# A change to a kernel

A Trainium2 kernel in raw Bass. Each change is traced through the code before it is run; then its result is given, and at the end why.

## The inputs

From the reference program:

~~~python
D_MODEL = 1024
BATCH = 1
SEQ = 512
DEPTH = 1
D_MIX = D_MODEL
HEAD_DIM = 64
ATTN_WIDTH = D_MIX // 2
CONV_WIDTH = D_MIX - ATTN_WIDTH
N_HEADS = ATTN_WIDTH // HEAD_DIM
N_KV_HEADS = 2
GQA_GROUP = N_HEADS // N_KV_HEADS
KV_WIDTH = N_KV_HEADS * HEAD_DIM
N_CONV_GROUPS = CONV_WIDTH // HEAD_DIM
WINDOW = 128
CONV_K = 3
IN_WIDTH = ATTN_WIDTH + 2 * KV_WIDTH + 3 * CONV_WIDTH
N_KEYS = 128
N_EXPERTS = N_KEYS * N_KEYS
PEER_HEADS = 8
PEER_TOPK = 16
D_KEY = 256
D_HALF = D_KEY // 2
PEER_CHUNK = 128
EPS = 1e-6
NEG = -1e30
DEPTH_2 = 2
N_MIXERS = 2
MLA_HEADS = 8
MLA_Q_LORA = 256
MLA_KV_LORA = 256
MLA_NOPE = 128
MLA_ROPE = 64
MLA_V = 128
ROPE_THETA = 10000.0
Q_BLOCK = 128
HGRN_HEADS = 8
HGRN_DK = D_MODEL // HGRN_HEADS
HGRN_DV = D_MODEL // HGRN_HEADS
HGRN_CHUNK = 64
D_FF = ((8 * D_MODEL // 3 + 255) // 256) * 256
D_PLE = 256
LN_EPS = 1e-5
RMS_EPS = 1e-6
DEEPNORM_ALPHA = (2 * DEPTH_2) ** 0.25
DEEPNORM_BETA = (8 * DEPTH_2) ** -0.25
_drawn_inputs = setup_inputs
def setup_inputs(seed=0):
    out = dict(first_inputs(seed))
    for name, value in second_inputs(seed + 1).items():
        if name != "x":
            out[name + "_2"] = value
    return out
def setup_inputs(seed=0):
    import zlib
    import numpy as np
    out = dict(_drawn_inputs(seed))
    spreads = {}
    factors = {'norm1_g': 3.454,
     'b_in': 3.007,
     'attn_sinks': 8.0,
     'attn_out_g': 5.021,
     'conv_out_g': 5.349,
     'b_out': 4.044,
     'norm2_g': 4.016,
     'final_g': 3.237,
     'mla_q_norm_2': 8.0,
     'mla_kv_norm_2': 8.0,
     'hgrn_lb_logits_2': 8.0,
     'hgrn_out_norm_2': 5.839}
    for name, (base, spread) in spreads.items():
        noise = np.random.default_rng([zlib.crc32(name.encode()), seed]).standard_normal(out[name].shape)
        drawn = base * np.exp(spread * noise) if base else spread * noise
        out[name] = __import__('jax').numpy.asarray(drawn.astype(out[name].dtype))
    for name, factor in factors.items():
        out[name] = (out[name] * factor).astype(out[name].dtype)
    return out
~~~

## The kernel

This version passes the check below. Parts that the changes do not touch are left out, as marked.

~~~python
import numpy as np
import concourse.bass as bass
from concourse import mybir
from contextlib import ExitStack
F32 = mybir.dt.float32
F32R = mybir.dt.float32r
U32 = mybir.dt.uint32
I32 = mybir.dt.int32
ALU = mybir.AluOpType
ACT = mybir.ActivationFunctionType
AX = mybir.AxisListType.X
PLANES = 74
P = 128
T = 512
D = 1024
KC = D // P
TB = T // P
RING = 4
SPLIT = 2
BLOCKS = 8
HEADS = 8
# ... lines 22 to 28 left out
FF = 22
ALPHA = (2 * 2) ** 0.25
NEG = -1e30
LOWEST = -3e38
CH = 64
# ... lines 34 to 40 stand in the diff
    PARTS += [(f"ffn_in{_i}", 2 * FF), (f"ffn_down{_i}", 24), (f"ple_gate{_i}", 8), (f"ple_proj{_i}", 2)]
FIRST = {}
NTILES = 0
for _name, _n in PARTS:
# ... lines 45 to 51 stand in the diff
_p = 0
for _name, _n in PRODUCTS:
    PROD[_name] = _p
    _p += _n
# ... lines 56 to 61 stand in the diff
for _name, _n in NORMS:
    NSQ[_name] = _s0
    _s0 += _n
SPLITS = [("norm1", 8), ("mix", 8), ("norm2", 8), ("x_mla", 8), ("cq", 2), ("ckv", 2), ("o_mla", 8), ("mix0", 8),
          ("ff0", FF), ("ffn0", 8), ("p0", 2), ("x_hgrn", 8), ("o_hgrn", 8), ("mix1", 8), ("ff1", FF), ("ffn1", 8),
          ("p1", 2)]
SPL = {}
_n0 = 0
for _name, _n in SPLITS:
    SPL[_name] = _n0
    _n0 += _n
PARTS_AT = dict(mixed=(32, 36), norm1=(0, 8), mix=(0, 8), norm2=(0, 8), x_mla=(0, 8),
                cq=(32, 36), ckv=(34, 38),
# ... lines 75 to 81 stand in the diff
COL = {}
_c = 0
for _name, _n in COLS:
    COL[_name] = _c
# ... lines 86 to 89 left out
def build(nc, stream, ada_w, x_in, params, positions, ple_in, out, gate_map, gelu_map):
    with ExitStack() as ctx:
        def sb(name, shape, dt=F32):
            return ctx.enter_context(nc.sbuf_tensor(name, shape, dt))
        def sem(name):
            return ctx.enter_context(nc.semaphore(name))
        ps = ctx.enter_context(nc.psum_tensor("ps", [P, 8, T], F32))
        ring = [sb(f"ring{i}", [P, BLOCKS, P]) for i in range(RING)]
        whi = [sb(f"whi{i}", [P, BLOCKS, P], F32R) for i in range(SPLIT)]
        wlo = [sb(f"wlo{i}", [P, BLOCKS, P], F32R) for i in range(SPLIT)]
# ... lines 100 to 104 left out
        parts = {name: [overlay(f"{name}_{side}", first, n, F32R) for side, first in zip(("hi", "lo"), PARTS_AT[name])]
# ... lines 106 to 109 left out
        A = sb("A", [P, PLANES, T])
# ... lines 111 to 116 left out
        ident = sb("ident", [P, P])
# ... lines 118 to 126 left out
        weights_loaded = [sem(f"weights_loaded{i}") for i in range(RING)]
# ... lines 128 to 134 left out
        lo_ready = sem("lo_ready")
        tiles_started = sem("tiles_started")
        product_ready = sem("product_ready")
        bank_free = sem("bank_free")
# ... lines 139 to 152 left out
        rstd_ready = sem("rstd_ready")
        spread_ready = sem("spread_ready")
        scaled_ready = sem("scaled_ready")
        h_ready = sem("h_ready")
# ... lines 157 to 163 stand in the diff
        sink_ready = sem("sink_ready")
        probs_ready = sem("probs_ready")
        pt_ready = sem("pt_ready")
        pt_taken = sem("pt_taken")
# ... lines 168 to 214 left out
        def col(name, j=0, n=1):
            return par[:, COL[name] + j:COL[name] + j + n]
        def plane(i):
            return A[:, i, :]
# ... lines 219 to 230 left out
        ADA_FIRST, ADA_RING, ADA_ROWS = 24, 0, (56, 58)
        ADA_BANKS = ((7, 1), (6, 5))
        def ada_group(g):
            first = ADA_FIRST + 8 * g if g < 4 else ADA_RING + 8 * ((g - 4) % 3)
            view = A[:, first:first + 8, :].rearrange("p (k a) t -> p k (a t)", a=2)
            return (view, ada_loaded[g], 16) if g < 4 else (view, ada_loaded[(g - 4) % 3], 32 + 16 * ((g - 4) // 3))
        def ada_row(part):
            return A[0:1, ADA_ROWS[part % 2]:ADA_ROWS[part % 2] + 2, :]
# ... lines 239 to 245 stand in the diff
        SCORES = 48
        GELU = 72
        UR, GR = 16, 24
        gate_ring = A[:, GR:GR + 8, :].rearrange("p (h x) t -> p h (x t)", h=2)\
# ... lines 250 to 255 left out
        DOWN, COS, SIN, ANG, POS, CQN, CKN, QN, QR, QS, KN, VM, OM = 16, 64, 65, 66, 71, 27, 29, 40, 48, 52, 56, 0, 8
        MPROBS, MPT = (64, 66), (68, 70)
        TMPO, CENTER, SG, UU, TMPD, TMPG, TMPP, PRAW = 40, 56, 16, 18, 0, 40, 48, 66
        HQ, HLF, HK, HV, HGT, HG, HKH, HKT, HO, HM, HE, HMASK = 16, 24, 32, 40, 48, 56, 64, 8, 64, 72, 0, 4
        STATES = [A[:, first:first + 2, :].rearrange("p a t -> p (a t)").rearrange("p (h e) -> p h e", h=HEADS)
                  for first in (6, 4)]
        def hi(name, j):
            return parts[name][0][:, j, :]
        def lo(name, j):
            return parts[name][1][:, j, :]
        NORM = {}
        NORM.update(norm1=(68, 72), heads=(68, 16), norm2=(68, 72), final=(68, 72),
                    cq=(68, 72), ckv=(68, 73), mix0=(68, 72), ffn0=(68, 72), hgrn=(0, 16), mix1=(68, 72),
                    ffn1=(68, 72))
# ... lines 270 to 276 left out
        PACKED = {"heads": pick_halves, "hgrn": pick_plane}
        RES = {"w_out": 0, "peer": 8, "mla": 16, "ffn0": 24, "ple0": 32, "hgrn": 40, "ffn1": 48, "ple1": 56}
        WIN_ORDER = (0, 2, 1, 3)
        UNITS = 8
        @block.tensor
        def _(pe):
            mm = nc.tensor.matmul
            def tile_in(tile, i=0):
                pe.wait_ge(split_ready, i + tile + 1)
                return whi[tile % SPLIT], wlo[tile % SPLIT]
            def three(out_, left, right, start, stop):
                (lh, ll), (rh, rl) = left, right
# ... lines 289 to 325 stand in the diff
                    def mean(j, i=0):
                        pe.wait_ge(residual_ready, i * per + RES[mean_of] + j + 1)
                        x = X[:, bass.ds(i * per + j, 1), :].rearrange("p a t -> p (a t)") if j < 0 else X[:, j, :]
                        return mm(ps[:, 4, :], ones[:], x, start=j == 0, stop=j == KC - 1)
# ... lines 330 to 333 left out
                    with pe.Fori(2, loops) as i:
                        some(t0, p0, i, per)
                        mean(-2, i)
                        mean(-1, i)
# ... lines 338 to 349 stand in the diff
                if g >= 2:
                    pe.wait_ge(root_ready, g - 1)
                for j in range(k):
                    c = NSQ[name] + j
                    pe.wait_ge(sq_ready, c + 1)
                    out_, left = ps[:, 2 + g % 2, :], ones[:]
                    if name in PACKED:
                        out_, left = ps[0:32, 2 + g % 2, :], PACKED[name][:, 28 - 4 * j:60 - 4 * j]
                    mm(out_, left, plane(NORM[name][0] + c % 4), start=j == 0, stop=j == k - 1).then_inc(sq_used, 1)
            def spread(name):
                pe.wait_ge(rstd_ready, NUMBER[name] + 1)
                for j in range(SUMMED[name]):
                    if j >= 2:
                        pe.wait_ge(scaled_ready, SCALED[name] + j - 1)
                    left = spread_halves[:, j, :]
                    if name == "hgrn":
                        left = ident[0:32, 4 * j:4 * j + 1].broadcast_to([32, P])
                    mm(ps[:, 4 + j % 2, :], left, A[0:32, NORM[name][1], :], start=True, stop=True)\
                        .then_inc(spread_ready, 1)
            def ada_sum(g):
                part = g // 2
                tiles, loaded, value = ada_group(g)
# ... lines 372 to 391 left out
            for g in range(4):
                ada_sum(g)
                if g == 1:
                    sums("norm1")
            ada_columns(0)
# ... lines 397 to 403 stand in the diff
                if u:
                    pe.wait_ge(exp_ready, u)
                lo = P if n == 0 else 0
                for g in range(4):
                    h = kv * 4 + WIN_ORDER[g]
                    r = slice(64 * (h % 2), 64 * (h % 2) + 64)
                    last = mm(ps[:, 2 + g // 2, (g % 2) * 256 + lo:(g % 2) * 256 + 256],
                              A[r, PQ + h // 2, n * P:(n + 1) * P], A[r, PKD + kv, (n - 1) * P + lo:(n + 1) * P],
                              start=True, stop=True)
# ... lines 413 to 425 stand in the diff
                pe.wait_ge(probs_ready, u + 1)
                kbs = [1] if n == 0 else [0, 1]
                pv = A[:, PROBS[u % 2]:PROBS[u % 2] + 2, :].rearrange("p a (h k) -> p (a h) k", h=2)
                if u:
                    pe.wait_ge(pt_taken, u)
                for g in range(4):
                    for kb in kbs:
                        i = g * 2 + kb
                        last = nc.tensor.transpose(ps[:, 4 + i // 4, (i % 4) * P:(i % 4) * P + P],
                                                   pv[:, g, kb * P:(kb + 1) * P], ident[:])
                last.then_inc(pt_ready, 1)
# ... lines 437 to 442 stand in the diff
                    for kb in kbs:
                        t0 = (n - 1 + kb) * P
                        last = mm(ps[64 * (h % 2):64 * (h % 2) + 64, 6, (h // 2) * P:(h // 2) * P + P],
                                  A[:, PV, t0 + kv * 64:t0 + kv * 64 + 64], ptv[:, g * 2 + kb, :],
# ... lines 447 to 450 left out
            spread("heads")
            pe.wait_ge(ada_ready, 6)
            linear("w_out", "mix")
# ... lines 454 to 460 stand in the diff
                        pe.wait_ge(bank_free, p + 1)
                        if t == 0 and tb == 0:
                            pe.wait_ge(bank_free, 2 + PROD["w_query"] + 16)
# ... lines 464 to 473 stand in the diff
                p = PROD["up"] + t + s
                if k == 0:
                    tile_in(FIRST["up"] + t + s, i * 2)
                    pe.wait_ge(bank_free, i * 2 + p + 1)
                wh, wl = (x[(FIRST["up"] + t + s) % SPLIT][:, k, :] for x in (whi, wlo))
                begun, last = three(ps[:, p % 2, :], (wh, wl), (hi("norm2", k), lo("norm2", k)), k == 0, k == KC - 1)
                if k == 0:
                    begun.then_inc(tiles_started, 1)
                if k == KC - 1:
                    last.then_inc(product_ready, 1)
# ... lines 484 to 494 left out
            for tb in range(TB):
# ... lines 496 to 504 left out
                with pe.Fori(0, AMONG[tb] // 2) as i:
                    for s in range(2):
                        for k in range(KC):
                            up_step(done, i, s, k)
                            for m in range(toks // KC):
                                at = s * toks + k * toks // KC + m
# ... lines 511 to 514 left out
                                out_ = ps_gates[:, at // 4 % 2, at % 4, :]
# ... lines 516 to 519 left out
            pe.wait_ge(bank_free, 2 + PROD["up"] + NKEY)
            pe.wait_ge(gate_bank_free, 2 + P)
            pe.wait_ge(route_taken, TB)
            def expert_down(n0, i=0):
                for s in range(4):
                    n = n0 + s
                    t = FIRST["down"] + n
                    wh, wl = tile_in(t, i * 4)
                    pe.wait_ge(mixed_lo, i * 4 + n + 1)
                    for d in range(8):
                        begun, last = three(ps[:, d, :], (wh[:, d, :], wl[:, d, :]), (hi("mixed", s), lo("mixed", s)),
                                            n == 0, n == NKEY - 1)
                        if d == 0:
                            begun.then_inc(tiles_started, 1)
# ... lines 534 to 538 left out
            expert_down(NKEY - 4)
            pe.wait_ge(residual_ready, RES["peer"] + 4)
            sums("final")
            linear("dqkv", "x_mla")
# ... lines 543 to 550 stand in the diff
                for g in range(2):
                    h = 2 * pair + g
                    out_ = ps[:, 2 + g, 0:(n + 1) * P]
                    mm(out_, A[:, QN + h, n * P:(n + 1) * P], A[:, KN + h, 0:(n + 1) * P], start=True, stop=False)
# ... lines 555 to 560 left out
            for m in range(16):
# ... lines 562 to 564 left out
                pe.wait_ge(probs_ready, UNITS + m + 1)
                pe.wait_ge(pt_taken, UNITS + m)
# ... lines 567 to 572 left out
                pe.wait_ge(pt_taken, UNITS + m + 1)
                pe.wait_ge(o_taken, UNITS + m)
# ... lines 575 to 581 left out
            def ffn_and_ple(i):
                linear(f"ffn_in{i}", f"mix{i}")
                linear(f"ffn_down{i}", f"ff{i}", kb=FF, mean_of=f"ffn{i}")
                sums(f"ffn{i}")
                linear(f"ple_gate{i}", f"ffn{i}")
# ... lines 587 to 593 stand in the diff
                if h >= 2:
                    pe.wait_ge(kt_taken, h - 1)
                for tb in range(TB):
                    last = nc.tensor.transpose(ps[:, 2 + h % 2, tb * P:(tb + 1) * P], A[:, HKH + h, tb * P:(tb + 1) * P],
# ... lines 598 to 612 left out
            n_units = HEADS * (LEVELS + 1)
# ... lines 614 to 655 left out
        def _(act):
            fn = nc.scalar.activation
            def take(name, j, out_, func=ACT.Copy, **kw):
                p = PROD[name] + j
                act.wait_ge(product_ready, p + 1)
                fn(out_, ps[:, p % 2, :], func, **kw).then_inc(bank_free, 1)
            def norm(name, src, ready, width, eps):
# ... lines 663 to 665 left out
                for j in range(k):
# ... lines 667 to 670 left out
                    fn(plane(NORM[name][0] + c % 4), src(j), ACT.Square).then_inc(sq_ready, 1)
                rows = 32 if name in PACKED else P
                act.wait_ge(sq_used, NSQ[name] + k)
                fn(A[0:rows, NORM[name][1], :], ps[0:rows, 2 + g % 2, :], ACT.Sqrt, scale=1.0 / width,
                   bias=eps_col[eps][0:rows]).then_inc(root_ready, 1)
            def high(name, src, ready, func=ACT.Copy, **kw):
                for j in range(dict(SPLITS)[name]):
                    ready(j)
                    fn(hi(name, j), src(j), func, **{k: x(j) for k, x in kw.items()}).then_inc(hi_ready, 1)
            def row_out(part):
                act.wait_ge(ada_used, 2 * part + 2)
                row = ada_row(part)
                for a, bank in enumerate(ADA_BANKS[part == 1]):
                    last = fn(row[:, a, :], ps[0:1, bank, :], ACT.Copy)
                last.then_inc(row_ready, 1)
            act.sem_inc(bank_free, 2)
            act.sem_inc(gate_bank_free, 2)
            act.wait_ge(params_loaded, 16)
            fn(cs[:], col("c", 0, 8), ACT.Silu).then_inc(silu_ready, 1)
            act.wait_ge(lb_in, 1)
            fn(small[:, 40:56], small[:, 40:56], ACT.Exp).then_inc(lb_exp, 1)
# ... lines 692 to 694 left out
            row_out(0)
            row_out(1)
            act.wait_ge(ada_ready, 2)
            high("norm1", lambda j: plane(TMPH + j), lambda j: act.wait_ge(scaled_ready, SCALED["norm1"] + j + 1),
# ... lines 699 to 709 stand in the diff
                        act.wait_ge(o_ready, b - 1)
                    turned_out(u)
                    if u + 1 < n_units:
                        exps(u + 1)
                    extra(u)
                    act.wait_ge(o_ready, b + 1)
                    o_out(u)
            def win_exps(u):
                n, kv = divmod(u, 2)
                lo = P if n == 0 else 0
# ... lines 720 to 723 left out
                fn(sm(u, 8, 4), sm(u, 4, 4), ACT.Exp).then_inc(sink_ready, 1)
                for g in range(4):
                    last = fn(pv[:, g, lo:2 * P], ps[:, 2 + g // 2, (g % 2) * 256 + lo:(g % 2) * 256 + 256], ACT.Exp,
                              bias=sm(u, g), accum_out=sm(u, 12 + g))
                last.then_inc(exp_ready, 1)
            def win_turned(u):
# ... lines 730 to 733 left out
                    src = src.rearrange("p (g k) t -> p g k t", k=2)[:, :, 1, :]
                    dst = dst.rearrange("p (g k) t -> p g k t", k=2)[:, :, 1, :]
                fn(dst, src, ACT.Copy).then_inc(pt_taken, 1)
            def win_out(u):
# ... lines 738 to 744 stand in the diff
            high("mix", lambda j: plane(MIX + j),
                 lambda j: act.wait_ge(scaled_ready, SCALED["heads"] + j + 1))
            for j in range(KC):
                take("w_out", j, plane(PQ + j), ACT.Identity, bias=col("b_out", j))
            norm("norm2", lambda j: X[:, j, :], lambda j: act.wait_ge(residual_ready, RES["w_out"] + j + 1), D, 1e-6)
# ... lines 750 to 758 left out
            def gelu_one(n0, s, i=0, waits=True):
# ... lines 760 to 762 left out
                act.wait_ge(product_ready, i * 2 + p + 1)
                fn(plane(GELU + s), ps[:, p % 2, :], ACT.Gelu).then_inc(bank_free, 1)
                act.wait_ge(bank_free, i * 2 + 2 + p + 1)
# ... lines 766 to 778 left out
            for tb in range(TB):
                for k in range(EARLY[tb]):
# ... lines 781 to 783 left out
                    if k == EXPS[tb]:
                        act.wait_ge(gate_in, tb + 1)
                        g_ap = routed[:, 2, :]
                        fn(g_ap, g_ap, ACT.Exp).then_inc(gate_exp, 1)
                done += EARLY[tb]
                act.wait_ge(route_turned, tb + 1)
                fn(turned[:, 0:3, :], ps[:, 2, 0:3 * P].rearrange("p (a t) -> p a t", a=3), ACT.Copy).then_inc(route_taken, 1)
                if tb == 0:
                    act.wait_ge(bank_free, 2 + PROD["keys"] + 16)
# ... lines 793 to 798 left out
                with act.Fori(0, AMONG[tb] // 2) as i:
                    for s in range(2):
                        for b in range(toks // 4):
                            at = s * toks + 4 * b
                            act.wait_ge(onehot_free, i * (2 * toks) + 4 + tb * P + at + 4)
# ... lines 804 to 815 left out
            def high_mixed(n, i=0, load=True):
                act.wait_ge(mixed_ready, i * 8 + n + 1)
                if n >= 4:
                    act.wait_ge(tiles_started, i * 8 + FIRST["down"] + n - 2)
                fn(hi("mixed", n % 4), plane(UR + n % 8), ACT.Copy).then_inc(mixed_hi, 1)
# ... lines 821 to 830 left out
            for q in range(2):
                act.wait_ge(gate_stored[q], 16 * TB)
# ... lines 833 to 838 left out
            act.wait_ge(gate_stored[2], 16 * TB)
# ... lines 840 to 842 left out
            act.wait_ge(gate_stored[3], 16 * TB)
# ... lines 844 to 849 left out
            fn(plane(COS), plane(COS), ACT.Sin).then_inc(rope_out, 1)
# ... lines 851 to 859 left out
            norm("cq", lambda j: plane(DOWN + j), lambda j: act.wait_ge(bank_free, 2 + PROD["dqkv"] + j + 1), 256, 1e-6)
            norm("ckv", lambda j: plane(DOWN + 2 + j), lambda j: act.wait_ge(bank_free, 2 + PROD["dqkv"] + 2 + j + 1), 256,
                 1e-6)
            high("cq", lambda j: plane(CQN + j), lambda j: act.wait_ge(scaled_ready, SCALED["cq"] + j + 1))
# ... lines 864 to 873 stand in the diff
                act.wait_ge(shift_ready, UNITS + m + 1)
                if m >= 2:
                    act.wait_ge(pt_ready, UNITS + m - 1)
                for g in range(2):
                    last = fn(A[:, MPROBS[m % 2] + g, 0:(n + 1) * P], ps[:, 2 + g, 0:(n + 1) * P], ACT.Exp,
                              bias=sm(m, g), scale=scale, accum_out=sm(m, 12 + g))
                last.then_inc(exp_ready, 1)
            def mla_turned(m):
                w = (m // 4 + 1) * P
                fn(A[:, MPT[m % 2]:MPT[m % 2] + 2, 0:w], ps[:, 4:6, 0:w], ACT.Copy).then_inc(pt_taken, 1)
            def mla_out(m):
                n, pair = divmod(m, 4)
                fn(A[:, OM + 2 * pair:OM + 2 * pair + 2, n * P:(n + 1) * P],
                   ps[:, 6, 0:2 * P].rearrange("p (c t) -> p c t", c=2), ACT.Copy).then_inc(o_taken, 1)
            attention(UNITS, 16, mla_exps, mla_turned, mla_out)
            high("o_mla", lambda j: plane(OM + j), lambda j: act.wait_ge(o_taken, UNITS + 16))
            for j in range(KC):
                take("w_o", j, plane(TMPO + j))
            def layer_norm(name, g, b):
                i = LN[name]
                norm(name, lambda j: plane(CENTER + j), lambda j: act.wait_ge(centered_ready, KC * i + j + 1), D, 1e-5)
                bias = [col(b, KC * int(name[-1]) + j) for j in range(KC)]
                high(name, lambda j: X[:, j, :], lambda j: act.wait_ge(scaled_ready, SCALED[name] + j + 1), ACT.Identity,
                     bias=lambda j: bias[j])
                for j in range(KC):
                    act.wait_ge(lo_ready, SPL[name] + j + 1)
                    fn(X[:, j, :], X[:, j, :], ACT.Identity, bias=bias[j]).then_inc(h_ready, 1)
            def ffn_and_ple(f):
# ... lines 902 to 904 left out
                with act.Fori(0, FF // 2) as i:
                    for j in range(2):
                        p = PROD[f"ffn_in{f}"] + 2 * j
                        act.wait_ge(product_ready, i * 4 + p + 1)
                        fn(plane(SG + j), ps[:, p % 2, :], ACT.Silu).then_inc(bank_free, 1)
                        act.wait_ge(product_ready, i * 4 + p + 2)
                        fn(plane(UU + j), ps[:, (p + 1) % 2, :], ACT.Copy).then_inc(bank_free, 1)
                        act.wait_ge(ff_ready, i * 2 + FF * f + j + 1)
# ... lines 913 to 923 left out
            high("x_hgrn", lambda j: X[:, j, :], lambda j: act.wait_ge(residual_ready, RES["ple0"] + j + 1))
            for j in range(8):
                take("hgrn_in", j, plane(HQ + j), ACT.Silu)
            for j in range(8):
                p = PROD["hgrn_in"] + 8 + j
                act.wait_ge(product_ready, p + 1)
                fn(plane(HLF + j), ps[:, p % 2, :], ACT.Sigmoid)
                fn(plane(HK + j), ps[:, p % 2, :], ACT.Sigmoid, scale=-1.0).then_inc(bank_free, 1)
            for h in range(HEADS):
# ... lines 933 to 945 stand in the diff
                act.wait_ge(kt_ready, h + 1)
                fn(plane(HKT + h), ps[:, 2 + h % 2, :], ACT.Copy).then_inc(kt_taken, 1)
            for h in range(HEADS):
                for lv in range(LEVELS):
                    e = h * LEVELS + lv
                    act.wait_ge(gap_ready, e + 1)
                    fn(plane(HE + e % 4), plane(HE + e % 4), ACT.Exp).then_inc(gap_exp, 1)
                if h:
                    act.wait_ge(intra_ready, (LEVELS + 1) * h)
                    fn(plane(HO + h - 1), ps[:, 4 + (h - 1) % 2, :], ACT.Copy).then_inc(intra_taken, 1)
            act.wait_ge(intra_ready, (LEVELS + 1) * HEADS)
            fn(plane(HO + HEADS - 1), ps[:, 4 + (HEADS - 1) % 2, :], ACT.Copy).then_inc(intra_taken, 1)
# ... lines 958 to 963 left out
        def _(dve):
            v = nc.vector
            own = Steps(dve, dve_step)
            def taken(name, j):
                dve.wait_ge(bank_free, 2 + PROD[name] + j + 1)
# ... lines 969 to 981 left out
            def low(name, j, src, shift=None):
                dve.wait_ge(hi_ready, SPL[name] + j + 1)
# ... lines 984 to 989 left out
                ins.then_inc(lo_ready, 1)
# ... lines 991 to 1003 left out
            t0, t1, t2 = small[:, 32:40], small[:, 40:48], small[:, 48:56]
# ... lines 1005 to 1007 left out
            v.tensor_tensor(t2, lb1, t0, ALU.subtract).then_inc(lb_in, 1)
# ... lines 1009 to 1022 left out
            def ada_take(part):
                dve.wait_ge(ada_sums, part + 1)
                v.tensor_tensor(ada_col(8 * part, 0, 8), ps[:, 0, 8 * part:8 * part + 8], col("b_ada", 8 * part, 8),
                                ALU.add).then_inc(ada_ready, 1)
            def modulation(part, at, gain):
                dve.wait_ge(ada_ready, at)
# ... lines 1029 to 1031 left out
            dve.wait_ge(x_loaded, 16)
            inverse("norm1")
            ada_take(0)
            ada_take(1)
# ... lines 1036 to 1045 stand in the diff
                lo = P if n == 0 else 0
                dve.wait_ge(scores_ready, u + 1)
                s = ps[:, 2:4, :].rearrange("p b (h k) -> p (b h) k", h=2)[:, :, lo:2 * P]
                own.do(v.scalar_tensor_tensor(out=s, in0=s, scalar=HD ** -0.5,
# ... lines 1050 to 1054 left out
                own.do(v.tensor_tensor(sm(u, 0, 4), sm(u, 0, 4), col("sinks", 4 * kv, 4), ALU.max))
                own.wait()
                own.do(v.tensor_tensor(sm(u, 4, 4), col("sinks", 4 * kv, 4), sm(u, 0, 4), ALU.subtract))
                v.tensor_scalar(sm(u, 0, 4), sm(u, 0, 4), -1.0, None, ALU.mult).then_inc(shift_ready, 1)
            def win_probs(u):
                n, kv = divmod(u, 2)
                lo = P if n == 0 else 0
# ... lines 1062 to 1084 left out
                    own.do(v.tensor_scalar(cp, zv[:, j, 2:T + 2], col("conv_w", 8 + j), None, ALU.mult))
                    own.wait()
                    own.do(v.scalar_tensor_tensor(out=cp, in0=zv[:, j, 1:T + 1], scalar=col("conv_w", 4 + j), in1=cp,
                                                  op0=ALU.mult, op1=ALU.add))
                    own.wait()
                    own.do(v.scalar_tensor_tensor(out=cp, in0=zv[:, j, 0:T], scalar=col("conv_w", j), in1=cp,
                                                  op0=ALU.mult, op1=ALU.add))
# ... lines 1092 to 1105 left out
            for j in range(KC):
                taken("w_out", j)
                v.scalar_tensor_tensor(out=X[:, j, :], in0=plane(PQ + j), scalar=ada_col(GATE1, j), in1=X[:, j, :],
                                       op0=ALU.mult, op1=ALU.add).then_inc(residual_ready, 1)
            modulation(SCALE2, 5, "norm2_g")
            inverse("norm2")
            dve.wait_ge(residual_ready, RES["w_out"] + KC)
# ... lines 1113 to 1345 left out
            def ffn_and_ple(f):
                layer_norm(f"mix{f}", "ln_mix_g", "ln_mix_b")
                ff_hi, ff_lo = parts[f"ff{f}"]
                with dve.Fori(0, FF // 2) as i:
                    for j in range(2):
                        dve.wait_ge(bank_free, i * 4 + 2 + PROD[f"ffn_in{f}"] + 2 * j + 2)
                        v.tensor_tensor(gated[:, j, :], plane(SG + j), plane(UU + j), ALU.mult).then_inc(ff_ready, 1)
                        dve.wait_ge(hi_ready, i * 2 + SPL[f"ff{f}"] + j + 1)
                        v.tensor_tensor(ff_lo[:, bass.ds(i * 2 + j, 1), :], gated[:, j:j + 1, :],
                                        ff_hi[:, bass.ds(i * 2 + j, 1), :].bitcast(F32), ALU.subtract)\
                            .then_inc(lo_ready, 1)
# ... lines 1357 to 1362 left out
                def add_ple(j):
# ... lines 1364 to 1366 left out
                    v.tensor_tensor(X[:, j, :], X[:, j, :], plane(TMPP + j), ALU.add).then_inc(residual_ready, 1)
# ... lines 1368 to 1403 left out
            def mask_pairs(u):
# ... lines 1405 to 1409 left out
                v.tensor_tensor(plane(HMASK + u % 2).rearrange("p (b t) -> p b t", b=TB),
                                ps[:, 6 + u % 2, :].rearrange("p (b t) -> p b t", b=TB),
                                mask.unsqueeze(1).broadcast_to([P, TB, P]), ALU.mult).then_inc(masked_ready, 1)
# ... lines 1413 to 1419 left out
            def update_state(c):
# ... lines 1421 to 1425 left out
                for h in range(HEADS):
                    d = ps[:, 2 + 2 * (c % 2) + h // 4, (h % 4) * P:(h % 4) * P + P]
                    new = STATES[c % 2][:, h, :]
                    if c == 0:
                        v.tensor_copy(new, d).then_inc(state_ready, 1)
                    else:
                        v.scalar_tensor_tensor(out=new, in0=STATES[(c - 1) % 2][:, h, :], scalar=dec[:, h, c:c + 1],
                                               in1=d, op0=ALU.mult, op1=ALU.add).then_inc(state_ready, 1)
# ... lines 1434 to 1451 left out
        def _(pool):
# ... lines 1453 to 1488 left out
            def split(slot, n, i=0):
                raw, h, rest = ring[slot], whi[slot % SPLIT], wlo[slot % SPLIT]
                pool.wait_ge(weights_loaded[slot], i * 16 + 16 * (n // RING + 1))
                if n >= SPLIT:
                    pool.wait_ge(tiles_started, i * RING + n - SPLIT + 2)
                pool.sem_inc(split_begun, 1)
                g.tensor_scalar(h[:], raw[:], 1.0, 0.0, ALU.mult, ALU.add).then_inc(whi_ready, 1)
                pool.wait_ge(whi_ready, i * RING + n + 1)
                g.tensor_tensor(rest[:], raw[:], h[:].bitcast(F32), ALU.subtract).then_inc(split_ready, 1)
            def split_tiles(n0, n1):
                loops = (n1 - n0) // RING
# ... lines 1500 to 1522 left out
        def _(sp):
            sp.dma_start(par[:], params).then_inc(params_loaded, 16)
            def load_ada(g):
                tiles, loaded, _ = ada_group(g)
                sp.dma_start(tiles, ada_w[4 * g:4 * g + 4].rearrange("k p n -> p k n")).then_inc(loaded, 16)
            for g in range(4):
                load_ada(g)
                if g == 1:
                    sp.dma_start(X[:], x_in).then_inc(x_loaded, 16)
            for s in range(RING):
                sp.dma_start(ring[s][:], stream[s]).then_inc(weights_loaded[s], 16)
            def refill(n, i=0):
                sp.wait_ge(split_ready, i * RING + n - RING + 1)
                sp.dma_start(ring[n % RING][:], stream[bass.ds(i * RING + n, 1)].rearrange("a p b n -> (a p) b n"))\
                    .then_inc(weights_loaded[n % RING], 16)
            def refills(n0, n1):
                loops = (n1 - n0) // RING
                with sp.Fori(0, loops) as i:
                    for n in range(n0, n0 + RING):
                        refill(n, i)
                for n in range(n0 + loops * RING, n1):
                    refill(n)
            refills(RING, FIRST["w_out"] + RING)
            sp.wait_ge(product_ready, PROD["w_in"] + 19)
            for g in range(4, 12):
# ... lines 1548 to 1554 stand in the diff
            sp.wait_ge(stored, 16 * KC)
def blocks(w):
    w = np.asarray(w)
    k, n = w.shape
    return w.reshape(k // P, P, n // P, P).transpose(0, 2, 1, 3)
def by_output(w, pad=0):
    b = blocks(w).transpose(1, 0, 2, 3)
    if pad:
        b = np.concatenate([b, np.zeros((b.shape[0], pad, P, P), b.dtype)], axis=1)
    return b.reshape(-1, P, P)
def columns(v, n=None):
    return np.asarray(v).reshape(-1, P).T
def kernel(**inputs):
# ... lines 1568 to 1570 left out
    parts = {}
# ... lines 1572 to 1577 left out
    keys = np.stack([a["peer_keys1"], a["peer_keys2"]], axis=1)
# ... lines 1579 to 1583 left out
    turn = np.r_[544:576, 512:544]
    parts["dqkv"] = by_output(w[:, np.r_[0:576, 512:576, turn, turn]])
    w = a["mla_w_uq_2"][0].reshape(256, HEADS, 192)
    parts["uq"] = by_output(np.concatenate([w[:, :, 0:128].reshape(256, -1), w[:, :, 128:192].reshape(256, -1),
# ... lines 1588 to 1594 stand in the diff
        parts[f"ffn_in{i}"] = by_output(w)
        parts[f"ffn_down{i}"] = by_output(a["ffn_w_down_2"][i], pad=24 - FF)
        parts[f"ple_gate{i}"] = by_output(a["ple_w_gate_2"][i])
# ... lines 1598 to 1604 stand in the diff
    stream = np.ascontiguousarray(flat.reshape(NTILES, BLOCKS, P, P).transpose(0, 2, 1, 3))
    freq = (10000.0 ** (-np.arange(0, 64, 2, dtype=np.float32) / np.float32(64))).astype(np.float32)
# ... lines 1607 to 1613 stand in the diff
        out_norm=columns(a["hgrn_out_norm_2"]), ln_mix_g=columns(a["ln_mix_g_2"]), ln_mix_b=columns(a["ln_mix_b_2"]),
        ln_ffn_g=columns(a["ln_ffn_g_2"]), ln_ffn_b=columns(a["ln_ffn_b_2"]),
        inv_freq=np.tile(freq, 4)[:, None], sin_sign=np.tile(sign, 2)[:, None])
    arrays = {
# ... lines 1618 to 1634 left out
~~~

## The check

Each version is built for the chip and then run in the instruction-level simulator with its race detector on. The run must end, and the outputs must be finite and agree with the reference within bounds. A version can fail by a data race, a semaphore race, a deadlock, NaN or inf, wrong values, a read of memory that it has not written, or a refusal by the build. The simulator fills memory that was never written with NaN and refuses most reads of bytes that still belong to an earlier tile.

## Change 1, to the kernel above

~~~diff
--- before.py
+++ after.py
@@ -34,7 +34,7 @@
 NCH = T // CH
 LEVELS = 6
 PARTS = [("w_in", 18), ("w_v", 1), ("w_out", 8), ("w_query", 16), ("keys", 2), ("up", NKEY), ("down", NKEY)]
-PARTS += [("dqkv", 6), ("uq", 4), ("uk", 2), ("uv", 2), ("w_o", 8)]
+PARTS += [("dqkv", 6), ("uq", 4), ("uv", 2), ("uk", 2), ("w_o", 8)]
 for _i in range(2):
     if _i:
         PARTS += [("hgrn_in", 16), ("hgrn_v", 8), ("hgrn_gate", 8), ("hgrn_o", 8)]
@@ -45,7 +45,7 @@
     FIRST[_name] = NTILES
     NTILES += _n
 PRODUCTS = [("w_in", 19), ("w_out", 8), ("w_query", 16), ("keys", 16), ("up", NKEY)]
-PRODUCTS += [("dqkv", 6), ("uq", 16), ("uk", 8), ("uv", 8), ("w_o", 8), ("ffn_in0", 2 * FF), ("ffn_down0", 8),
+PRODUCTS += [("dqkv", 6), ("uq", 16), ("uv", 8), ("uk", 8), ("w_o", 8), ("ffn_in0", 2 * FF), ("ffn_down0", 8),
              ("ple_gate0", 8), ("ple_proj0", 8), ("hgrn_in", 32), ("hgrn_o", 8), ("ffn_in1", 2 * FF),
              ("ffn_down1", 8), ("ple_gate1", 8), ("ple_proj1", 8)]
 PROD = {}
@@ -56,6 +56,10 @@
 NORMS = [("norm1", KC), ("heads", KC), ("norm2", KC), ("final", KC), ("cq", 2), ("ckv", 2), ("mix0", KC), ("ffn0", KC),
          ("hgrn", HEADS), ("mix1", KC), ("ffn1", KC)]
 SUMMED = dict(NORMS)
+EASED = {}
+for _name, _at in (("uv", 0), ("hgrn_in", 16)):
+    for _q in range(2):
+        EASED[PROD[_name] + _at + 8 + _q] = 2 + PROD[_name] + _at + (PROD[_name] + _at + _q) % 2 + 1
 NUMBER = {_name: _i for _i, (_name, _) in enumerate(NORMS)}
 NSQ = {}
 _s0 = 0
@@ -75,7 +79,7 @@
                 o_mla=(24, 32), mix0=(0, 8), ff0=(22, 44), ffn0=(22, 30), p0=(58, 60), x_hgrn=(0, 8),
                 o_hgrn=(24, 32), mix1=(0, 8), ff1=(22, 44), ffn1=(22, 30), p1=(58, 60))
 HFF = 20
-COLS = [("c", 8), ("b_ada", 48), ("norm1_g", 8), ("b_in", 18), ("b_v", 128), ("sinks", 8), ("conv_w", 12),
+COLS = [("c", 8), ("b_ada", 48), ("norm1_g", 8), ("b_in", 18), ("b_v", 1), ("sinks", 8), ("conv_w", 12),
         ("attn_out_g", 4), ("conv_out_g", 4), ("b_out", 8), ("norm2_g", 8), ("final_g", 8), ("q_norm", 2),
         ("kv_norm", 2), ("lb", 16), ("out_norm", 8), ("ln_mix_g", 16), ("ln_mix_b", 16), ("ln_ffn_g", 16),
         ("ln_ffn_b", 16), ("inv_freq", 1), ("sin_sign", 1)]
@@ -157,7 +161,8 @@
         residual_ready = sem("residual_ready")
         mean_ready = sem("mean_ready")
         centered_ready = sem("centered_ready")
-        bias_ready = sem("bias_ready")
+        v_turned = sem("v_turned")
+        v_taken = sem("v_taken")
         scores_ready = sem("scores_ready")
         shift_ready = sem("shift_ready")
         exp_ready = sem("exp_ready")
@@ -239,7 +244,7 @@
         GS1, LB, OMLB = 0, 8, 16
         TMPH = 16
         PQ, PKD, PB_, PCG, PU, PV = 24, 28, 30, 34, 38, 42
-        ATT, Z, MIX = 43, 47, 52
+        ATT, Z, MIX, VT = 43, 47, 52, 68
         PROBS, PT = (60, 62), (64, 66)
         zv = A[:, Z:Z + 5, :].rearrange("p a t -> p (a t)")[:, 0:4 * (T + 2)].rearrange("p (c t) -> p c t", c=4)
         STAGE = 16
@@ -289,37 +294,42 @@
                 first = mm(out_, lh, rh, start=start, stop=False)
                 mm(out_, lh, rl, start=False, stop=False)
                 return first, mm(out_, ll, rh, start=False, stop=stop)
-            def linear(name, operand, kb=8, by_token=False, tiles=None, first=0, count=None,
-                       mean_of=None):
+            def by_token(tiles, operand, kb, p0):
+                pe.wait_ge(bank_free, 2 + p0)
+                for k in range(kb):
+                    wh, wl = tile_in(FIRST[tiles] + k)
+                    pe.wait_ge(lo_ready, SPL[operand] + k + 1)
+                    for j in range(2 * TB):
+                        r, f = slice(j // 2 * P, j // 2 * P + P), slice(j % 2 * 4, j % 2 * 4 + 4)
+                        right = tuple(x[:, f, :].rearrange("p b n -> p (b n)") for x in (wh, wl))
+                        begun, last = three(ps[:, j, :], (hi(operand, k)[:, r], lo(operand, k)[:, r]), right, k == 0,
+                                            k == kb - 1)
+                        if j == 0:
+                            begun.then_inc(tiles_started, 1)
+                        if k == kb - 1:
+                            last.then_inc(product_ready, 1)
+            def linear(name, operand, kb=8, tiles=None, first=0, count=None, mean_of=None):
                 t0 = FIRST[tiles or name]
                 p0 = p_first = PROD[name] + first
                 pad = 8 * -(-kb // 8) if kb > 8 else kb
                 n = dict(PRODUCTS)[name] if count is None else count
                 body = max(SPLIT, 2 * pad // 8)
                 per = body * 8 // pad
-                def some(t0, p0, i, np_):
+                def some(t0, p0, i, np_, eased={}):
                     for q in range(np_):
                         p = p0 + q
-                        pe.wait_ge(bank_free, i * per + p + 1)
-                        for tb in range(TB if by_token else 1):
-                            for b in range(kb):
-                                s, w = divmod(q * pad + b, 8)
-                                new = w == 0 and tb == 0
-                                if new:
-                                    tile_in(t0 + s, i * body)
-                                wh, wl = (x[(t0 + s) % SPLIT][:, w, :] for x in (whi, wlo))
-                                xh, xl = hi(operand, b), lo(operand, b)
-                                if p == p_first and tb == 0:
-                                    pe.wait_ge(lo_ready, SPL[operand] + b + 1)
-                                out_ = ps[:, p % 2, :]
-                                left, right = (wh, wl), (xh, xl)
-                                if by_token:
-                                    r = slice(tb * P, (tb + 1) * P)
-                                    out_ = ps[:, p % 2, r]
-                                    left, right = (xh[:, r], xl[:, r]), (wh, wl)
-                                begun, last = three(out_, left, right, b == 0, b == kb - 1)
-                                if new:
-                                    begun.then_inc(tiles_started, 1)
+                        pe.wait_ge(bank_free, i * per + eased.get(p, p + 1))
+                        for b in range(kb):
+                            s, w = divmod(q * pad + b, 8)
+                            if w == 0:
+                                tile_in(t0 + s, i * body)
+                            wh, wl = (x[(t0 + s) % SPLIT][:, w, :] for x in (whi, wlo))
+                            if p == p_first:
+                                pe.wait_ge(lo_ready, SPL[operand] + b + 1)
+                            begun, last = three(ps[:, p % 2, :], (wh, wl), (hi(operand, b), lo(operand, b)), b == 0,
+                                                b == kb - 1)
+                            if w == 0:
+                                begun.then_inc(tiles_started, 1)
                         last.then_inc(product_ready, 1)
                 loops = n // per
                 if mean_of:
@@ -338,12 +348,14 @@
                     mean(KC - 2)
                     mean(KC - 1).then_inc(mean_ready, 1)
                 elif loops > 1:
-                    with pe.Fori(0, loops) as i:
+                    if p0 in EASED:
+                        some(t0, p0, 0, per, EASED)
+                    with pe.Fori(int(p0 in EASED), loops) as i:
                         some(t0, p0, i, per)
                     if n > loops * per:
                         some(t0 + loops * body, p0 + loops * per, 0, n - loops * per)
                 else:
-                    some(t0, p0, 0, n)
+                    some(t0, p0, 0, n, EASED)
             def sums(name):
                 k = SUMMED[name]
                 g = NUMBER[name]
@@ -397,7 +409,7 @@
             ada_columns(1)
             pe.wait_ge(ada_ready, 2)
             linear("w_in", "norm1", count=18)
-            linear("w_in", "norm1", by_token=True, tiles="w_v", first=18, count=1)
+            linear("w_in", "norm1", tiles="w_v", first=18, count=1)
             pe.wait_ge(consts_ready, 1)
             def win_scores(u):
                 n, kv = divmod(u, 2)
@@ -413,13 +425,16 @@
                 last.then_inc(scores_ready, 1)
             pe.wait_ge(bank_free, 2 + PROD["w_in"] + 6)
             win_scores(0)
-            pe.wait_ge(bias_ready, 1)
             for u in range(UNITS):
                 n, kv = divmod(u, 2)
                 if u + 1 < UNITS:
                     win_scores(u + 1)
                 if u == 0:
                     pe.wait_ge(bank_free, 2 + PROD["w_in"] + 19)
+                    for tb in range(TB):
+                        r = slice(tb * P, (tb + 1) * P)
+                        last = nc.tensor.transpose(ps[:, 6, r], A[:, VT, r], ident[:])
+                    last.then_inc(v_turned, 1)
                 elif u % 2 == 0:
                     ada_columns(u // 2 + 1)
                 ada_sum(4 + u)
@@ -437,6 +452,8 @@
                 pe.wait_ge(pt_taken, u + 1)
                 if u:
                     pe.wait_ge(o_taken, u)
+                else:
+                    pe.wait_ge(v_taken, 1)
                 ptv = A[:, PT[u % 2]:PT[u % 2] + 2, :].rearrange("p a (h k) -> p (a h) k", h=4)
                 for g in range(4):
                     h = WIN_ORDER[g]
@@ -454,7 +471,8 @@
             sums("norm2")
             linear("w_query", "norm2")
             for t in range(2):
-                wh, wl = (x[:].bitcast(F32) for x in tile_in(FIRST["keys"] + t))
+                tile_in(FIRST["keys"] + t)
+                raw = ring[(FIRST["keys"] + t) % RING]
                 for tb in range(TB):
                     for f in range(2):
                         p = PROD["keys"] + t * 8 + tb * 2 + f
@@ -464,10 +482,9 @@
                         for j in range(4):
                             hh = t * 8 + f * 4 + j
                             q = A[:, STAGE + hh, tb * P:(tb + 1) * P]
-                            begun = mm(ps[:, p % 2, j * P:(j + 1) * P], q, wh[:, f * 4 + j, :], start=True, stop=False)
-                            last = mm(ps[:, p % 2, j * P:(j + 1) * P], q, wl[:, f * 4 + j, :], start=False, stop=True)
+                            last = mm(ps[:, p % 2, j * P:(j + 1) * P], q, raw[:, f * 4 + j, :], start=True, stop=True)
                             if tb == 0 and f == 0 and j == 0:
-                                begun.then_inc(tiles_started, 1)
+                                last.then_inc(tiles_started, 1)
                         last.then_inc(product_ready, 1)
             ps_gates = ps[:, 6:8, :].rearrange("p b (t i) -> p b t i", t=4)
             def up_step(t, i, s, k):
@@ -543,8 +560,9 @@
             sums("cq")
             sums("ckv")
             linear("uq", "cq", kb=2)
+            by_token("uv", "ckv", 2, PROD["uv"])
             linear("uk", "ckv", kb=2)
-            linear("uv", "ckv", kb=2, by_token=True)
+            pe.wait_ge(bank_free, 2 + PROD["uk"] + 8)
             def mla_scores(m):
                 n, pair = divmod(m, 4)
                 pe.wait_ge(exp_ready, UNITS + m)
@@ -587,7 +605,7 @@
                 linear(f"ple_proj{i}", f"p{i}", kb=2)
             ffn_and_ple(0)
             linear("hgrn_in", "x_hgrn", count=16)
-            linear("hgrn_in", "x_hgrn", by_token=True, tiles="hgrn_v", first=16, count=8)
+            by_token("hgrn_v", "x_hgrn", KC, PROD["hgrn_in"] + 16)
             linear("hgrn_in", "x_hgrn", tiles="hgrn_gate", first=24, count=8)
             for h in range(HEADS):
                 pe.wait_ge(khat_ready, h + 1)
@@ -699,11 +717,12 @@
                  ACT.Identity, bias=lambda j: ada_col(SHIFT1, j))
             for j in range(18):
                 take("w_in", j, plane(PQ + j), ACT.Identity, bias=col("b_in", j))
-            take("w_in", 18, plane(PV))
-            def attention(base, n_units, exps, turned_out, o_out, extra=lambda u: None):
+            take("w_in", 18, plane(VT), ACT.Identity, bias=col("b_v"))
+            def attention(base, n_units, exps, turned_out, o_out, extra=lambda u: None, first=lambda: None):
                 for u in range(n_units):
                     if u == 0:
                         exps(0)
+                        first()
                     b = base + u
                     act.wait_ge(pt_ready, b + 1)
                     if b - base >= 2:
@@ -738,7 +757,11 @@
                 n, kv = divmod(u, 2)
                 fn(A[:, ATT + 2 * kv:ATT + 2 * kv + 2, n * P:(n + 1) * P],
                    ps[:, 6, 0:2 * P].rearrange("p (c t) -> p c t", c=2), ACT.Copy).then_inc(o_taken, 1)
-            attention(0, UNITS, win_exps, win_turned, win_out, lambda u: row_out(u // 2 + 2) if u % 2 else None)
+            def win_values():
+                act.wait_ge(v_turned, 1)
+                fn(plane(PV), ps[:, 6, :], ACT.Copy).then_inc(v_taken, 1)
+            attention(0, UNITS, win_exps, win_turned, win_out, lambda u: row_out(u // 2 + 2) if u % 2 else None,
+                      win_values)
             act.wait_ge(o_taken, UNITS)
             norm("heads", lambda j: plane(ATT + j) if j < 4 else zv[:, j - 4, 2:T + 2],
                  lambda j: act.wait_ge(conv_ready, j - 3) if j >= 4 else None, HD, 1e-6)
@@ -864,10 +887,14 @@
             high("ckv", lambda j: plane(CKN + j), lambda j: act.wait_ge(scaled_ready, SCALED["ckv"] + j + 1))
             for j in range(16):
                 take("uq", j, plane(QN + j))
+            def take_values(name, at, first):
+                for j in range(2 * TB):
+                    act.wait_ge(product_ready, PROD[name] + at + j + 1)
+                    fn(A[:, first + 4 * (j % 2):first + 4 * (j % 2) + 4, j // 2 * P:j // 2 * P + P],
+                       ps[:, j, :].rearrange("p (h e) -> p h e", h=4), ACT.Copy).then_inc(bank_free, 1)
+            take_values("uv", 0, VM)
             for j in range(8):
                 take("uk", j, plane(KN + j))
-            for j in range(8):
-                take("uv", j, plane(VM + j))
             scale = 192 ** -0.5
             def mla_exps(m):
                 n, pair = divmod(m, 4)
@@ -933,13 +960,13 @@
                 act.wait_ge(forget_in, h + 1)
                 fn(plane(HLF + h), plane(HLF + h), ACT.Ln).then_inc(log_ready, 1)
             for h in range(HEADS):
-                take("hgrn_in", 16 + h, plane(HV + h))
                 act.wait_ge(cum_ready, h + 1)
                 fn(plane(HLF + h), plane(HG + h), ACT.Exp).then_inc(decay_ready, 1)
                 act.wait_ge(decay_in, h + 1)
                 fn(plane(HKH + h), plane(HKH + h), ACT.Exp).then_inc(decay_ready, 1)
             ends = A[:, HG:HG + 8, :].rearrange("p h (c t) -> p h c t", c=NCH)[:, :, :, CH - 1]
             fn(dec[:], ends, ACT.Exp).then_inc(decay_ready, 1)
+            take_values("hgrn_in", 16, HV)
             for j in range(8):
                 take("hgrn_in", 24 + j, plane(HGT + j), ACT.Silu)
             for h in range(HEADS):
@@ -1036,10 +1063,6 @@
             modulation(SCALE1, 2, "norm1_g")
             behind(KC, lambda j: scaled("norm1", j, X[:, j, :], small[:, GS1 + j:GS1 + j + 1], plane(TMPH + j)),
                    lambda j: low("norm1", j, plane(TMPH + j), ada_col(SHIFT1, j)))
-            taken("w_in", 18)
-            pv3 = plane(PV).rearrange("p (b c) -> p b c", b=TB)
-            v.tensor_tensor(pv3, pv3, col("b_v", 0, P).unsqueeze(1).broadcast_to([P, TB, P]), ALU.add)\
-                .then_inc(bias_ready, 1)
             dve.wait_ge(consts_ready, 1)
             def win_shift(u):
                 n, kv = divmod(u, 2)
@@ -1548,7 +1571,11 @@
                 if g >= 7:
                     sp.wait_ge(ada_used, g - 2)
                 load_ada(g)
-            refills(FIRST["w_out"] + RING, NTILES)
+            refills(FIRST["w_out"] + RING, FIRST["keys"] + RING)
+            for t in range(2):
+                sp.wait_ge(product_ready, PROD["keys"] + 8 * (t + 1))
+                refill(FIRST["keys"] + RING + t)
+            refills(FIRST["keys"] + RING + 2, NTILES)
             for j in range(KC):
                 sp.wait_ge(residual_ready, RES["ple1"] + j + 1)
                 sp.dma_start(out[:, j, :], X[:, j, :]).then_inc(stored, 16)
@@ -1588,7 +1615,7 @@
                                             w[:, :, np.r_[160:192, 128:160]].reshape(256, -1)], axis=1))
     w = a["mla_w_ukv_2"][0].reshape(256, HEADS, 256)
     parts["uk"] = by_output(w[:, :, 0:128].reshape(256, -1))
-    parts["uv"] = by_output(w[:, :, 128:256].reshape(256, -1))
+    parts["uv"] = blocks(w[:, :, 128:256].reshape(256, -1)).reshape(-1, P, P)
     parts["w_o"] = by_output(a["mla_w_o_2"][0])
     for i in range(2):
         w = a["ffn_w_in_2"][i].reshape(D, 2, FF, P).transpose(0, 2, 1, 3).reshape(D, -1)
@@ -1598,7 +1625,7 @@
         parts[f"ple_proj{i}"] = by_output(a["ple_w_proj_2"][i])
     w = a["hgrn_w_in_2"][0]
     parts["hgrn_in"] = by_output(w[:, 0:2048])
-    parts["hgrn_v"] = by_output(w[:, 2048:3072])
+    parts["hgrn_v"] = blocks(w[:, 2048:3072]).reshape(-1, P, P)
     parts["hgrn_gate"] = by_output(w[:, 3072:4096])
     parts["hgrn_o"] = by_output(a["hgrn_w_o_2"][0])
     flat = np.concatenate([parts[name] for name, n in PARTS if n])
@@ -1607,7 +1634,7 @@
     sign = np.repeat([-1.0, 1.0], 32)
     cols = dict(
         c=columns(a["c"]), b_ada=columns(a["b_ada"]), norm1_g=columns(a["norm1_g"]), b_in=columns(b[pick]),
-        b_v=np.broadcast_to(b[640:768], (P, P)), sinks=np.broadcast_to(a["attn_sinks"][[0, 2, 1, 3, 4, 6, 5, 7]], (P, 8)),
+        b_v=columns(b[640:768]), sinks=np.broadcast_to(a["attn_sinks"][[0, 2, 1, 3, 4, 6, 5, 7]], (P, 8)),
         conv_w=columns(a["conv_w"]), attn_out_g=columns(a["attn_out_g"]), conv_out_g=columns(a["conv_out_g"]),
         b_out=columns(a["b_out"]), norm2_g=columns(a["norm2_g"]), final_g=columns(a["final_g"]),
         q_norm=columns(a["mla_q_norm_2"]), kv_norm=columns(a["mla_kv_norm_2"]), lb=columns(a["hgrn_lb_logits_2"]),
~~~

### Trace

1. The hunks in order.
- PARTS and PRODUCTS: `uv` moves before `uk`.
- `EASED`: new bank_free values for the first two products after each by-token group.
- COLS: `b_v` goes from 128 columns to 1.
- Semaphores: `bias_ready` goes, `v_turned` and `v_taken` arrive. `VT` is plane 68.
- PE: a new `by_token` over banks 0 to 7; `linear` loses its token form and gains `eased`; Fori may start at 1.
- PE: w_v becomes feature-major, with four transposes into bank 6 and a `v_taken` wait.
- PE keys: matmuls read `ring` directly. uv runs before uk, with a wait before the MLA scores; hgrn_v uses `by_token`.
- ACT: VT take, `win_values`, `take_values`; hgrn values move after the decay exps.
- DVE: the bias add and its `taken` wait go.
- SP: the refills that reuse the keys slots wait for product_ready.
- Host: uv and hgrn_v layouts, and `b_v`.

2. Numbers. PROD: w_in 0, w_out 19, w_query 27, keys 43, up 59, dqkv 187 (NKEY = 128), uq 193, uv 209, uk 217, w_o 225, ffn_in0 233, ffn_down0 277, ple_gate0 285, ple_proj0 293, hgrn_in 301. FIRST: w_v 18, w_out 19, w_query 27, keys 43, up 45.

3. Does EASED free the right bank? bank_free starts at 2. Product 217 uses bank 1. Its value is 2+209+209%2+1 = 213, meaning values j=0 and j=1 have left, and bank 1 is j=1. Product 218 uses bank 0 and waits for 212, meaning j=0. Product 219 waits for 220, so product 217 is taken. For hgrn, product 325 uses bank 1 and waits for 2+317+1+1 = 321; product 326 uses bank 0 and waits for 320. All four match.

4. Does the peeled loop skip or repeat a product? The gate has kb=8, body=2, per=2, loops=4. The peel emits 325 and 326 from two tiles. Fori from 1 emits 327/328 at i=1, up to 331/332 at i=3, with tile_in offset i*2. At i=1 the wait is 2+325+1 = 328, so product 325 is out of bank 1. uk has per=8 and loops=1 and takes the else branch with EASED. Other groups in the `elif loops > 1` branch start at 0. The count closes.

5. `by_token` arithmetic. For tile k, `blocks(w)` gives row block k with its eight output blocks, so a moving operand `x[:, f, :]` is 4×128 = 512 contiguous columns, one bank. The stationary is 128 tokens of feature block k. j=0 writes bank 0 (tokens 0-127, heads 0-3); j=7 writes bank 7 (tokens 384-511, heads 4-7). k=0 starts each bank and the last k stops it, one group per bank. The Trainium skill's PSUM page limits a matmul to one bank and lets the starting matmul clear bits only there, so the eight open groups do not disturb each other. uv uses 2 tiles and hgrn_v 8, matching PARTS.

6. Is the tile handshake kept? tiles_started rises once per tile at j=0. The splitter of tile n waits for n, so tile n-1 has begun and tile n-2's matmuls are past, since matmuls complete in program order by the skill's TensorE page. product_ready gets eight increments in the last k. `take_values` j reads bank j after PROD+at+j+1 and writes plane first+4*(j%2)+h at tokens j//2. That is the old layout.

7. Could banks 2 to 7 still have readers when by_token starts? For uv, bank_free ≥ 211 drains uq; the ckv lo parts depend on both norm roots, which read banks 2 and 3. The expert outputs feed X and then x_mla. For hgrn, x_hgrn depends on the ple0 residual, behind the mean in bank 4 and the norm in bank 3. After uv, bank_free ≥ 2+217+8 precedes the scores in banks 2 and 3. Gate product 332 waits for 333, past all value takes, before the k transposes. No reader remains.

8. Is VM (planes 0-7) written too early? It shares planes with x_mla hi, read by dqkv, which finished before cq and ckv existed. The ckv operands are planes 34-35 and 38-39, untouched by VM, and KN at 56. Clear.

9. Window V. Product 18 becomes features by tokens, bias per partition in `columns(b[640:768])`, shape [128, 1]. VT plane 68 last held norm1 squares; ACT waited for sq_used before its root. PE transposes after bank_free ≥ 21. The output is token rows at tb*128+feature, what the PV matmul reads. F32 in and out is legal.

10. Bank 6 before and after. Ada part 1 used banks 6 and 5, read by `row_out(1)` on ACT before the w_in takes. Later parts use 7 and 1. ACT copies bank 6 to PV after v_turned; PE writes attention output there only after v_taken. The heads norm rewrites plane 68 on ACT later, after v_turned was observed. Ordered.

11. Can the startup lock? ACT does exps(0), then `win_values`. PE issues win_scores(1), needing exp_ready 1, which exps(0) supplies; then it transposes and raises v_turned. Afterwards ACT waits for pt_ready 1 and PE for pt_taken 1 and v_taken 1. No cycle.

12. The removed DVE wait also covered takes 6-17 for the convolution inputs. The first scores prove only part: PE's product 18 waited for bank_free 19, which leaves product 17 open. After exp_ready 1, however, ACT has passed all 19 takes. The convolution's own wait and position are in lines left out, so this is not settled in print.

13. Keys read `raw`. tile_in waits for split_ready, which follows weights_loaded on Pool, so bytes are present. Tiles 43 and 44 sit in slots 3 and 0. `refills(23, 47)` is six full rounds, ending at tile 46. Tile 47 overwrites slot 3 after product_ready 51, tile 48 slot 0 after 59: all eight products of each t. refill also waits for split_ready. The next range starts at 49. Tiles 45 and 46 are already requested, and keys need no later tile, so SP's wait cannot starve them. tiles_started still rises once per keys tile.

14. HGRN reorder. by_token needs bank_free 319, from takes 0-15, ahead of ACT's decay loop. ACT needs only DVE's cum_ready and decay_in there. Those DVE lines are left out; the printed plane roles show no value operand in them. HV 40-47 is separate from HLF, HG and HKH.

15. Forecast: the riskiest new access is the PE read of `ring` for keys, closed by `sp.wait_ge(product_ready, PROD["keys"] + 8 * (t + 1))`. The remaining doubt is the unseen DVE convolution ordering and any unseen user of plane 68. No printed line yields a failure, so the version should pass.

Verdict before the run: it passes the check (chance of passing: 80 in 100).

### Result

The version passed the check. It also gave the right result on a Trainium2 chip.

## Why change 1 passed

A near version failed with a data race:

~~~text
PsumBankConflict: PSUM bank conflict (core 0): PE WRITE(ps) and the earlier Activation READ(ps) both use PSUM bank 1, partitions 0-31, and nothing orders them: the earlier instruction is Activation instruction #1242 and engine PE is only synchronized with Activation instructions through #1237.
Prior Instruction I-8053 : ACT Activation wait:S[product_ready]>=326 out=[dt.float32@A_set+24576:[[37888, 128], [1, 512]]] in=[dt.float32@ps_set+512:[[4096, 128], [1, 512]], 0, 1, 0] func=ActivationFunctionType.Silu  update:S[bank_free]++1
[cut]
~~~

From that version to this one:

~~~diff
--- before.py
+++ after.py
@@ -316,8 +316,8 @@
                 body = max(SPLIT, 2 * pad // 8)
                 per = body * 8 // pad
-                def some(t0, p0, i, np_):
+                def some(t0, p0, i, np_, eased={}):
                     for q in range(np_):
                         p = p0 + q
-                        pe.wait_ge(bank_free, i * per + EASED.get(p, p + 1))
+                        pe.wait_ge(bank_free, i * per + eased.get(p, p + 1))
                         for b in range(kb):
                             s, w = divmod(q * pad + b, 8)
@@ -349,10 +349,12 @@
                     mean(KC - 1).then_inc(mean_ready, 1)
                 elif loops > 1:
-                    with pe.Fori(0, loops) as i:
+                    if p0 in EASED:
+                        some(t0, p0, 0, per, EASED)
+                    with pe.Fori(int(p0 in EASED), loops) as i:
                         some(t0, p0, i, per)
                     if n > loops * per:
                         some(t0 + loops * body, p0 + loops * per, 0, n - loops * per)
                 else:
-                    some(t0, p0, 0, n)
+                    some(t0, p0, 0, n, EASED)
             def sums(name):
                 k = SUMMED[name]
~~~

The weakest place is the bank_free value for gate products after `by_token`. ACT frees banks 0 to 7 in order, so product 325 may write bank 1 at 321 and product 326 bank 0 at 320. That offset holds only for the first pair. Product 327, also bank 1, must wait until product 325 is taken: 2 + 325 + 1 = 328. The kernel peels the pair with `some(t0, p0, 0, per, EASED)` and starts the loop with `pe.Fori(int(p0 in EASED), loops)`. Trip 1 then waits for 1*2 + 325 + 1 = 328.

The near version kept `EASED.get(p, p + 1)` inside `pe.Fori(0, loops)`, so trip 1 waited for 2 + 321 = 323, reached by the take of product 320. The message fits: the ACT read of bank 1 waits for product_ready 326, so it is product 325's Silu take, instruction #1242. PE was synchronized through #1237, five takes earlier, which fits product 320. The write is therefore likely product 327; the message does not number it.

The deciding rule, that a PE write needs ordering after another engine's read in the same bank and quadrant, comes from the message and from the Trainium skill's PSUM page. The loop arithmetic comes from the code. The passing version also ran correctly on the chip.

The trace in hindsight. The forecast was right. Step 4 decided it: it put the peel at products 325 and 326 and found 328 for product 327, the value the near version lacked; step 3 supplied the eased values 321 and 320. Step 12 left the convolution's order open and step 14 the DVE decay lines, both on left-out code. Step 8's plane sharing rests on the unprinted `overlay`, and step 2 takes `NKEY` as 128. The result shows no race from the removed `taken("w_in", 18)` or the moved value takes in this version, though it does not say which unseen line orders them.

To carry over. When a special first-use semaphore value is placed in a loop that adds a per-trip offset, compute the second trip's wait for the same PSUM bank and check that it covers the take from the first trip.
